# A change to a kernel

A Trainium2 kernel in raw Bass. Each change is traced through the code before it is run; then its result is given, and at the end why.

## The inputs

From the reference program:

~~~python
D_MODEL = 1024
BATCH = 1
SEQ = 256
DEPTH = 2
GRID_W = 64
CTX_LEN = 256
MIX_WIDTH = D_MODEL
RWKV_WIDTH = MIX_WIDTH // 2
CONV_WIDTH = MIX_WIDTH - RWKV_WIDTH
HEAD_SIZE = 64
RWKV_HEADS = RWKV_WIDTH // HEAD_SIZE
DECAY_LORA = 64
ICLR_LORA = 64
GATE_LORA = 128
CONV_K = 3
D_FF = 7 * D_MODEL // 2
N_EXPERTS = 8
TOP_K = 2
N_DENSE = (DEPTH + 1) // 2
N_MOE = DEPTH // 2
DN_ALPHA = (2 * DEPTH) ** 0.25
DN_BETA = (8 * DEPTH) ** -0.25
LN_EPS = 1e-5
GN_EPS = 64e-5
NORM_EPS = 1e-12
PROJ_SIZES = (RWKV_WIDTH, RWKV_WIDTH, RWKV_WIDTH, 2 * DECAY_LORA, 2 * ICLR_LORA, GATE_LORA, CONV_WIDTH, CONV_WIDTH, CONV_WIDTH)
PROJ_COLS = sum(PROJ_SIZES)
SPLIT_IDX = tuple(sum(PROJ_SIZES[:i + 1]) for i in range(len(PROJ_SIZES) - 1))
VALUE_GROUPS = (2, 8)
kernel_name = "hybrid_rwkv7_shortconv_moe_deepnorm_dit"
~~~

The reference program's inputs, by name, type and shape:

~~~text
x: float32 [1, 256, 1024]
c: float32 [1, 1024]
ctx: float32 [1, 256, 1024]
c_ctx: float32 [1024]
w_mod: float32 [2, 1024, 6144]
b_mod: float32 [2, 6144]
w_in: float32 [2, 1024, 3456]
rk_w0: float32 [2, 2, 512]
rk_w2: float32 [2, 2, 64, 512]
rk_a0: float32 [2, 2, 512]
rk_a2: float32 [2, 2, 64, 512]
rk_kk: float32 [2, 512]
rk_ka: float32 [2, 512]
rk_rk: float32 [2, 8, 64]
rk_g2: float32 [2, 128, 512]
rk_lnx_g: float32 [2, 512]
rk_lnx_b: float32 [2, 512]
conv_w: float32 [2, 3, 512]
w_out: float32 [2, 1024, 1024]
ln1_g: float32 [2, 1024]
ln1_b: float32 [2, 1024]
ln2_g: float32 [2, 1024]
ln2_b: float32 [2, 1024]
ffn_w1: float32 [1, 1024, 3584]
ffn_w3: float32 [1, 1024, 3584]
ffn_w2: float32 [1, 3584, 1024]
router_w: float32 [1, 1024, 8]
router_b: float32 [1, 8]
moe_w1: float32 [1, 8, 1024, 3584]
moe_w3: float32 [1, 8, 1024, 3584]
moe_w2: float32 [1, 8, 3584, 1024]
~~~

## The kernel

This version passes the check below. Parts that the changes do not touch are left out, as marked.

~~~python
import concourse.bass as bass
from concourse import mybir
from contextlib import ExitStack
def hybrid_kernel(nc, x, c, ctx, c_ctx, w_mod, b_mod, w_in, rk_w0, rk_w2, rk_a0, rk_a2, rk_kk, rk_ka, rk_rk, rk_g2,
                  rk_lnx_g, rk_lnx_b, conv_w, w_out, ln1_g, ln1_b, ln2_g, ln2_b, ffn_w1, ffn_w3, ffn_w2,
                  router_w, router_b, moe_w1, moe_w3, moe_w2, out):
    fp32 = mybir.dt.float32
    i32 = mybir.dt.int32
    f32r = mybir.dt.float32r
    ALU = mybir.AluOpType
    ACT = mybir.ActivationFunctionType
    AX = mybir.AxisListType
    P = 128
    L = w_mod.shape[0]
    D = x.shape[2]
    KD = D // P
    TC, TL = ctx.shape[1], x.shape[1]
    T = TC + TL
# ... lines 19 to 22 left out
    NT = T // P
    GRID = 64
    FF = ffn_w1.shape[2]
    NE = moe_w1.shape[1]
# ... lines 27 to 30 left out
    UNIT = 2048
    MRING = 7
    MUNIT = 4096
    SLOTS = 96
    CHUNKS = [(c, min(1024, FF - c)) for c in range(0, FF, 1024)]
    BIG = 1.0e6
    es = ExitStack()
    with es:
        def sb(name, shape, dt=fp32):
            return es.enter_context(nc.sbuf_tensor(name, shape, dt))
        sems = {}
        def sem(name):
            if name not in sems:
                sems[name] = es.enter_context(nc.semaphore(name))
            return sems[name]
        def wait(eng, name, value):
            if isinstance(value, int) and value <= 0:
# ... lines 48 to 53 stand in the diff
        tri_c = sb("tri_c", [P, 4, HS])
        above = sb("above", [P, P])
        ident_c = sb("ident_c", [P, HS])
# ... lines 57 to 61 left out
        mc = sb("mc", [P, L, 2, 6 * KD])
# ... lines 63 to 69 left out
        at = 0
# ... lines 71 to 79 left out
        o_hb = o_x + 2 * NP * NT * (P + 1)
        o_mix = o_hb + KD * T
# ... lines 82 to 89 left out
        def area(off, *dims):
            n = 1
            for d in dims:
                n *= d
            assert off + n <= SIZE, (off, n)
            v = arena[:, off:off + n]
            if len(dims) == 1:
                return v
            names = "abcdef"[:len(dims)]
            return v.rearrange(f"p ({' '.join(names)}) -> p {' '.join(names)}", **dict(zip(names, dims)))
# ... lines 100 to 102 left out
        X = area(o_x, KD, T)
# ... lines 104 to 163 left out
        ps = es.enter_context(nc.psum_tensor("bank", [P, 8, 512], fp32))
        bank = [ps[:, i, :] for i in range(8)]
        def pk(b, *dims):
            names = "abcdef"[:len(dims)]
            n = 1
            for d in dims:
                n *= d
            return bank[b][:, 0:n].rearrange(f"p ({' '.join(names)}) -> p {' '.join(names)}", **dict(zip(names, dims)))
# ... lines 172 to 239 left out
        def split_hi(act, i):
# ... lines 241 to 246 left out
            act.activation(split_views(key)[0], slot_view(key), ACT.Copy).then_inc(sem("w_hi"), 1)
        def split_lo(pool, i):
            hi, lo = split_views(splits[i][0])
            pool.wait_ge(sem("w_hi"), i + 1)
            pool.tensor_tensor(lo, slot_view(splits[i][0]), hi, ALU.subtract).then_inc(sem("w_lo"), 1)
# ... lines 252 to 268 left out
        def half(i):
            return slice(HS * i, HS * i + HS)
        def blk(i):
            return slice(32 * i, 32 * i + 32)
# ... lines 273 to 295 left out
        NI = NE + TL * 2 // SLOTS
        NC = len(CHUNKS)
        rw = sb("rw", [P, KD, NE])
        rb = sb("rb", [P, NE])
        o_m = o_ring + 14 * UNIT
        table_at = [o_m + 5888]
        def table(*dims):
            n = 1
            for d in dims:
                n *= d
            v = area(table_at[0], *dims)
            table_at[0] += n
            return v
        logit = table(2, NE)
        top_v = table(2, 8)
        top_i = table(2, 8).bitcast(mybir.dt.uint32)
        top_f = table(2, 8)
# ... lines 313 to 339 stand in the diff
            return MUNIT // (D if kind == "w2" else CHUNKS[s][1])
        def units_of(kind, s):
            n = (CHUNKS[s][1] if kind == "w2" else D) // P // unit_rows((kind, s, 0))
            return [(kind, s, part) for part in range(n)]
        order = []
        for s in range(NC):
# ... lines 346 to 364 left out
        def moe_sp(sp):
            def load(e, i, j):
                kind, s, part = order[j]
                r0, n = P * unit_rows(order[j]) * part, P * unit_rows(order[j])
                if kind == "w2":
                    w, rows, cols = moe_w2, slice(CHUNKS[s][0] + r0, CHUNKS[s][0] + r0 + n), slice(0, D)
                else:
                    w, rows, cols = moe_w1 if kind == "w1" else moe_w3, slice(r0, r0 + n), \
                        slice(CHUNKS[s][0], CHUNKS[s][0] + CHUNKS[s][1])
                src = w[0][bass.ds(e, 1)][0, rows, cols] if e is not None else w[0, 0, rows, cols]
                if i is not None:
                    sp.wait_ge(sem("m_unit"), NU * i + (j - MRING + 1))
                    sp.sem_inc(sem("m_turn"), 1)
                sp.dma_start(moe_slot(j), src.rearrange("(k p) n -> p k n", p=P)) \
                  .then_inc(sem(f"slot{j % MRING}"), 16)
            sp.wait_ge(sem("out_mm"), KD * L)
            for j in range(MRING):
                load(None, None, j)
            sp.wait_ge(sem("items"), 1)
            last = sp.value_load(it_i[0:1, 2 * NI:2 * NI + 1], min_val=NE - 1, max_val=NI - 1)
            with sp.Fori(0, last) as i:
                e = sp.value_load(it_i[0:1, bass.ds(i, 1)], min_val=0, max_val=NE - 1)
                for j in range(MRING, NU):
                    load(e, i, j)
                e1_ = sp.value_load(it_i[0:1, bass.ds(i + 1, 1)], min_val=0, max_val=NE - 1)
                for j in range(MRING):
                    load(e1_, i + 1, j)
# ... lines 392 to 397 stand in the diff
                    act.wait_ge(sem("xtkT"), 2 * t + h + 1)
# ... lines 399 to 404 stand in the diff
                    act.activation(XG[:, 4 * r:4 * r + 4, :], pk(r, 4, SLOTS), ACT.Copy).then_inc(sem("m_xg"), 1)
            def gate_rows(i, s):
                act.wait_ge(sem("m_tr"), NC * i + s + 1)
                src, n = turned(4, s)
                act.activation(GT[:, 0:n], src, ACT.Copy).then_inc(sem("m_gt"), 1)
            def item(i, more):
                for s in range(NC):
                    act.wait_ge(sem("m_unit"), NU * i + place[units_of("w1", s)[-1]] + 1)
                    act.wait_ge(sem("m_g"), NC * i + s + 1)
                    for src, cols in spans(0, s):
                        ins = act.activation(SGM[:, cols], src, ACT.Sigmoid)
# ... lines 416 to 429 stand in the diff
            with act.Fori(0, last) as i:
                item(i, True)
            item(last, False)
            ln_act(3, slice(TC, T), 1, "ln2g", "ln2b")
            for t in range(2):
                for h in range(2):
                    n = 2 * t + h
                    act.wait_ge(sem("outT"), n + 1)
                    ins = act.activation(OUTT[:, t, 512 * h:512 * h + 512], bank[n][:], ACT.Copy)
            ins.then_inc(sem("fin"), 1)
        def moe_dve(dve, ln_dve, modulate, link):
            modulate(1, 3, 3, 4, (1,), ("ln_x", 2 * KD), False)
# ... lines 442 to 455 stand in the diff
            dve.wait_ge(sem("router_mm"), 1)
            dve.wait_ge(sem("router_load"), 32)
            link(tt(logit, pk(0, 2, NE), rb[:, None, :].to_broadcast([P, 2, NE]), ALU.add))
# ... lines 459 to 462 left out
            tt(gw[:, 0, :], top_v[:, :, 1], top_v[:, :, 0], ALU.subtract).then_inc(sem("gate_d"), 1)
            for n in range(2):
                for t in range(2):
                    link(ts(one_hot[:, n, t], io[:, 0:NE], top_f[:, t, n:n + 1], None, ALU.is_equal))
            tt(chosen, one_hot[:, 0], one_hot[:, 1], ALU.add).then_inc(sem("chosen"), 1)
            dve.wait_ge(sem("rank_mm"), 1)
# ... lines 469 to 552 stand in the diff
            mm = nc.tensor.matmul
            pe.wait_ge(sem("router_load"), 32)
            pe.wait_ge(sem("h_ready"), 4 * KD)
            for t in range(2):
                for k in range(KD):
                    ins = mm(pk(0, 2, NE)[:, t], HB[:, k, TC + P * t:TC + P * (t + 1)], rw[:, k, :], start=(k == 0),
                             stop=(k == KD - 1))
            ins.then_inc(sem("router_mm"), 1)
            for t in range(2):
                for h in range(2):
                    wait(pe, "xtk", 2 * t + h - 1)
                    for k in range(4):
                        ins = nc.tensor.transpose(bank[1 + h][:, k * P:(k + 1) * P],
                                                  HB[:, 4 * h + k, TC + P * t:TC + P * (t + 1)], ident)
                    ins.then_inc(sem("xtkT"), 1)
            pe.wait_ge(sem("chosen"), 1)
            ps = pk(3, 3, NE)
            mm(ps[:, 0], above[:], chosen[:, 0], start=True, stop=True)
            mm(ps[:, 1], above[:], chosen[:, 1], start=True, stop=False)
# ... lines 572 to 603 stand in the diff
                        mm(bank[b][64 * h + 32 * c:64 * h + 32 * c + 32, 0:n // 2], xa[:, 32 * c:32 * c + 32],
                           w[:, n // 2 * h:n // 2 * (h + 1)], start=first, stop=last)
                for q in range(4):
                    ins = mm(bank[b + 1][blk(q), 0:n // 4], xb, w[:, n // 4 * q:n // 4 * (q + 1)], start=first, stop=last)
# ... lines 608 to 611 left out
            def hidden(i, kind, s):
                pe.wait_ge(sem("m_s" if kind == "w1" else "m_g"), NC * i + s + 1)
                k = 0
                for u in units_of(kind, s):
                    wait_slot(i, place[u])
                    for r in range(unit_rows(u)):
                        ins = tiled(0 if kind == "w1" else 2, CHUNKS[s][1], XG[:, k, 0:NS_A], XG[:, k, NS_A:SLOTS],
                                    moe_slot(place[u])[:, r], k == 0, k == KD - 1)
                        k += 1
# ... lines 621 to 632 stand in the diff
                ins.then_inc(sem("m_tr"), 1)
            def down(i, s):
                pe.wait_ge(sem("m_gt"), NC * i + s + 1 + 1)
                if s == 0:
                    pe.wait_ge(sem("m_ys"), i + 1)
# ... lines 638 to 640 left out
                for u in units_of("w2", s):
                    wait_slot(i, place[u])
                    for r in range(unit_rows(u)):
                        h, q = f // na, f // nb
                        ins = tiled(6, D, GT[:, f % na, NS_A * h:NS_A * h + NS_A], GT[:, na + f % nb, NS_B * q:NS_B * q + NS_B],
                                    moe_slot(place[u])[:, r], s == 0 and f == 0, s == NC - 1 and f == n // P - 1)
                        f += 1
                    ins.then_inc(sem("m_unit"), 1)
            def item(i, more):
                pe.wait_ge(sem("m_xg"), 2 * i + 2)
                for s in range(NC):
# ... lines 652 to 670 stand in the diff
                if more:
                    gather(i + 1)
                down(i, NC - 1)
            gather(0)
            pe.wait_ge(sem("items"), 1)
            last = pe.value_load(it_i[0:1, 2 * NI:2 * NI + 1], min_val=NE - 1, max_val=NI - 1)
# ... lines 677 to 684 stand in the diff
                    n = 2 * t + h
                    for k in range(4):
                        if t == 0:
                            pe.wait_ge(sem("ln_x"), 3 * KD + 4 * h + k + 1)
                        ins = nc.tensor.transpose(bank[n][:, k * P:(k + 1) * P], X[:, 4 * h + k, TC + P * t:TC + P * (t + 1)],
                                                  ident)
# ... lines 691 to 693 left out
        def _(sp):
            for i, (src, nk, nm, _) in enumerate(units):
                if i >= RING:
                    for free in units[i - RING][3]:
                        wait(sp, *free)
                for l in range(L):
                    if i == index[("out", l, 0)]:
                        sp.wait_ge(sem("y_done"), YTOT[l])
                        sp.wait_ge(sem("state_done"), UTOT[l])
                key = [k for k, v in index.items() if v == i][0]
                sp.dma_start(slot_view(key), src).then_inc(sem(f"slot{i % RING}"), 16)
            moe_sp(sp)
            sp.wait_ge(sem("fin"), 1)
            sp.dma_start(out[0].rearrange("(t p) d -> p t d", p=P), area(o_mix, 2, D)).then_inc(sem("out_dma"), 16)
            sp.wait_ge(sem("out_dma"), 16)
        @block.gpsimd
        def _(pool):
            pc = [0]
            def link(ins):
                pc[0] += 1
                ins.then_inc(sem("pool_chain"), 1)
                pool.wait_ge(sem("pool_chain"), pc[0])
# ... lines 716 to 736 left out
            for i, (base, cm, st) in enumerate(((-1, -1, 1), (-1, 1, -1), (0, -1, 1), (0, 1, -1))):
                v = tri[:, i, :]
                link(nc.gpsimd.memset(v, 1.0))
                ins = nc.gpsimd.affine_select(out=v, in_=v, compare_op=ALU.is_ge, fill=0.0, base=base,
# ... lines 741 to 743 left out
            for i in range(2):
                link(nc.gpsimd.tensor_copy(tri_c[half(i)], tri[half(i), :, half(i)]))
            for d in range(2):
                for i in range(2):
                    link(nc.gpsimd.tensor_tensor(level_c[half(i), d], level[half(i), :, half(i)],
                                                 tri[half(i), d:d + 1, half(i)].to_broadcast([HS, 6, HS]), ALU.mult))
            pool.sem_inc(sem("consts"), 1)
            for l in range(L):
                wait(pool, *(("xT", KD) if l == 0 else ("mix_lo", KD * l)))
                nc.gpsimd.memset(w2z, 0.0).then_inc(sem("zeroed"), 1)
                for u in range((NCT + 1) // 2):
                    split_lo(pool, split_of["in", l, u])
                pool.wait_ge(sem("q_in"), l + 1)
                nc.gpsimd.tensor_tensor(Qflat, Qflat, qm[:].unsqueeze(2).to_broadcast([P, 2 * NP * NT, P + 1]),
                                        ALU.subtract).then_inc(sem("q_done"), 1)
# ... lines 759 to 763 left out
                for st in range(8):
                    d, cn = st // 4, 8 * l + st
                    for k in range(6):
                        for q in range(2):
# ... lines 768 to 776 left out
                            nc.gpsimd.tensor_tensor(w["LM"][:, k], w["LC"],
                                                    level_c[:, d, k, None].to_broadcast([P, 4, HS]), ALU.mult) \
# ... lines 779 to 783 left out
                for i, k in enumerate(list(range(NP, KD)) + list(range(NP))):
                    if i == NP:
                        split_lo(pool, split_of["out", l, 0])
                    pool.wait_ge(sem("mix_hi"), KD * l + i + 1)
                    nc.gpsimd.tensor_tensor(HL[k][:, rtok], MIX[:, k, rtok], HH[k][:, rtok], ALU.subtract) \
                        .then_inc(sem("mix_lo"), 1)
                for i in range(split_of["out", l, 0] + 1, split_of["in", 1, 0] if l == 0 else len(splits)):
# ... lines 791 to 796 stand in the diff
                if l:
                    wait(act, "par_T", l)
                srcs = [(b_mod[l], "b_mod"), (rk_w0[l], "w0"), (rk_a0[l], "a0"), (rk_kk[l], "kk"), (rk_ka[l], "ka"),
# ... lines 800 to 812 left out
            act.dma_start(xrows[:, 0:TC // P, :], ctx[0].rearrange("(t p) d -> p t d", p=P)).then_inc(sem("x_load"), 16)
            act.dma_start(xrows[:, TC // P:NT, :], x[0].rearrange("(t p) d -> p t d", p=P)).then_inc(sem("x_load"), 16)
# ... lines 815 to 817 left out
            for k in range(KD):
                act.wait_ge(sem("xT"), k + 1)
                act.activation(X[:, k, :], bank[k % 4][:], ACT.Copy).then_inc(sem("xT_act"), 1)
            def mod_rows(m):
                wait(act, "mod_mm", 8 + KD * m)
                wait(act, "mod_T", m)
                act.activation(mrow[:], bank[mod_bank[m]][:], ACT.Copy).then_inc(sem("mod_rows"), 1)
            def ln_act(n, tok, l, g, b):
                for k in range(KD):
# ... lines 827 to 829 left out
                    act.activation(SQ[:, k % 2, tok], X[:, k, tok], ACT.Square).then_inc(sem("ln_sq"), 1)
# ... lines 831 to 836 left out
            def hi_parts(n):
                for k in range(KD):
                    act.wait_ge(sem("h_ready"), KD * n + k + 1)
                    act.activation(HH[k][:, :], HT[:, k % 2], ACT.Copy).then_inc(sem("h_hi"), 1)
            mod_rows(0)
            for l in range(L):
# ... lines 843 to 849 left out
                for ct in range(NCT):
# ... lines 851 to 864 left out
                    if ct == 2:
                        act.wait_ge(sem("xa"), 2 * l + 1)
                        act.dma_start(x_store, X).then_inc(sem("x_out"), 16)
# ... lines 868 to 906 left out
                def corner(st, q):
# ... lines 908 to 912 left out
                    act.activation(lc, sc[:, :, :, 0:HS], ACT.Copy).then_inc(sem("act_lc"), 1)
                def turned(st, q):
                    cn = 8 * l + st
                    act.wait_ge(sem("pe_tk"), 2 * cn + q + 1)
                    act.activation(wk[q]["BK"][cn % 2], pk(4 * q + 3, 4, P), ACT.Copy).then_inc(sem("act_tab"), 1)
                def product(st, k):
                    cn = 8 * l + st
                    for q in range(2):
                        act.wait_ge(sem("pe_x"), (5 * cn + k - 1) * 2 + q + 1)
                        act.activation(wk[q]["XT"], ps[:, 4 * q:4 * q + 2, 0:2 * P], ACT.Copy).then_inc(sem("act_xs"), 1)
                def z_in(st, z, q):
                    act.wait_ge(sem("pe_zi"), 4 * (8 * l + st) + 2 * z + q + 1)
                    act.activation(wk[q]["ZI"], ps[:, 4 * q + 2:4 * q + 4, 2 * P:3 * P], ACT.Copy).then_inc(sem("act_zi"), 1)
                def z_out(st, z, q):
                    i = z if st < 4 else 1 - z
                    act.wait_ge(sem("pe_z"), 4 * (8 * l + st) + 2 * z + q + 1)
                    act.activation(wk[q]["ZS"][half(i)].rearrange("s h p n -> s h (p n)"),
                                   ps[half(i), 4 * q + 2:4 * q + 4, 3 * P:4 * P], ACT.Copy).then_inc(sem("act_z"), 1)
                def turned_last(st, q):
                    act.wait_ge(sem("pe_tt"), 2 * (8 * l + st) + q + 1)
                    act.activation(wk[q]["TF"], ps[:, 4 * q:4 * q + 2, P:2 * P], ACT.Copy).then_inc(sem("act_t5"), 1)
# ... lines 934 to 936 left out
                for t in range(NT):
                    act.wait_ge(sem("vT"), NT * l + t + 1)
                    act.activation(VTK[:, t], pk(t, NP, P), ACT.Copy).then_inc(sem("vtok"), 1)
# ... lines 940 to 944 left out
                for st in range(8):
# ... lines 946 to 956 left out
                    elif st == 6:
                        act.wait_ge(sem("x_out"), 16 * (l + 1))
                        act.wait_ge(sem("ex"), 8 * (l + 1))
                        act.dma_start(X, x_store).then_inc(sem("x_in"), 16)
                    if st == 7:
                        act.wait_ge(sem("conv"), NP * (l + 1))
                        for k in range(NP, KD):
                            act.activation(HH[k][:, LTOK(l)], MIX[:, k, LTOK(l)], ACT.Copy).then_inc(sem("mix_hi"), 1)
# ... lines 965 to 998 left out
                for k in range(NP):
                    act.wait_ge(sem("mix"), NP * l + k + 1)
                    act.activation(HH[k][:, rtok], MIX[:, k, rtok], ACT.Copy).then_inc(sem("mix_hi"), 1)
# ... lines 1002 to 1004 left out
                if l == 0:
                    s0 = split_of[("w1", 0, 0)]
                    split_hi(act, s0)
                    split_hi(act, s0 + 1)
                ln_act(2 * l, LTOK(l), l, "ln1g", "ln1b")
                if l == 0:
                    hi_parts(1)
                    NG = FF // 256
                    for j, ((kind, _, g), _) in enumerate(splits[s0:s0 + 3 * NG]):
                        if kind == "w1":
                            for f in (2 * g, 2 * g + 1):
# ... lines 1016 to 1020 left out
                        elif kind == "w3":
                            for f in (2 * g, 2 * g + 1):
                                act.wait_ge(sem("ffn_g"), f + 1)
                                wait(act, "ffn_y", KD * (g - 1))
                                act.activation(GH[f % 4], FP[:, f % 2], ACT.Copy).then_inc(sem("ffn_ghi"), 1)
# ... lines 1026 to 1032 left out
        def _(dve):
            ch = [0]
            def link(ins):
                ch[0] += 1
                ins.then_inc(sem("dve_chain"), 1)
                dve.wait_ge(sem("dve_chain"), ch[0])
# ... lines 1039 to 1044 left out
            def params(l):
                dve.wait_ge(sem("par_T"), l + 1)
                link(nc.vector.tensor_copy(par[:, l, :], bank[4][:, 0:P]))
                nc.vector.tensor_scalar(one_ka[:, l, :], par[:, l, COLS["ka"]:COLS["ka"] + NP], -1.0, 1.0,
                                        ALU.mult, ALU.add).then_inc(sem("par"), 1)
# ... lines 1050 to 1070 left out
            def h_lo(n, k):
                dve.wait_ge(sem("h_hi"), KD * n + k + 1)
                nc.vector.tensor_tensor(HL[k][:, :], HT[:, k % 2], HH[k][:, :], ALU.subtract).then_inc(sem("h_lo"), 1)
            def modulate(l, n, shift, scale, streams, first, cut_):
# ... lines 1075 to 1091 left out
                nc.vector.tensor_scalar(X[:, :, tok], X[:, :, tok], ALPHA, None, ALU.mult).then_inc(sem("xa"), 1)
            def ln_dve(n, tok):
# ... lines 1094 to 1098 left out
                nc.vector.tensor_scalar(RSTD[:, tok], bank[5][:, tok], LN_EPS, None, ALU.add).then_inc(sem("ln_ve"), 1)
# ... lines 1100 to 1102 left out
                for k in range(KD):
                    nc.vector.tensor_tensor(X[:, k, tok], X[:, k, tok], RSTD[:, tok], ALU.mult).then_inc(sem("ln_norm"), 1)
            mod_cols(0)
            dve.wait_ge(sem("consts"), 2)
            for l in range(L):
# ... lines 1108 to 1110 left out
                def conv(j):
                    stt = nc.vector.scalar_tensor_tensor
# ... lines 1113 to 1115 left out
                    rows = [(m[:, TC:T].rearrange("p (r w) -> p r w", w=GRID),
# ... lines 1117 to 1125 left out
                for ct in range(NCT):
# ... lines 1127 to 1137 left out
                    if 0 <= ct - 16 < 2 * NP:
# ... lines 1139 to 1146 left out
                        if i == 2 * NP - 1:
# ... lines 1148 to 1150 left out
                            nc.vector.tensor_tensor(qt[:], Qflat[:, :, P], qm[:], ALU.subtract).then_inc(sem("q_in"), 1)
# ... lines 1152 to 1186 left out
                dve.sem_inc(sem("prep_done"), 1)
# ... lines 1188 to 1227 left out
                        nc.vector.tensor_tensor(wk[q]["T"][cn % 2], wk[q]["T"][cn % 2],
                                                ident_c[:, None].to_broadcast([P, 4, HS]), ALU.add) \
                            .then_inc(sem("dve_t0"), 1)
                def level_t(st, k):
                    cn = 8 * l + st
                    for q in range(2):
# ... lines 1234 to 1241 left out
                        nc.vector.tensor_tensor(t_, t_, u_, ALU.add).then_inc(sem("dve_t"), 1)
# ... lines 1243 to 1327 left out
                for j in range(NP):
                    dve.wait_ge(sem("gn_mm"), NP * l + j + 1)
                    nc.vector.scalar_tensor_tensor(out=Y[:, j, rtok], in0=bank[j % 2][:, rtok], scalar=-1.0 / HS,
                                                   in1=Y[:, j, rtok], op0=ALU.mult, op1=ALU.add).then_inc(sem("gn_d"), 1)
# ... lines 1332 to 1360 left out
                if l == 0:
                    modulate(0, 1, 3, 4, (0, 1), ("ln_x", 0), True)
                    def acc(g):
                        for m in range(KD):
# ... lines 1365 to 1368 left out
                            else:
                                if m == 0:
                                    wait(dve, "ffn_acc", KD * g)
                                nc.vector.tensor_tensor(FACC[:, m], FACC[:, m], src, ALU.add).then_inc(sem("ffn_acc"), 1)
# ... lines 1373 to 1406 left out
        def _(pe):
            mm, mm_t = nc.tensor.matmul, nc.tensor.transpose
            pe.wait_ge(sem("consts"), 1)
            pe.wait_ge(sem("c_load"), 32)
            nc.tensor.transpose(bank[5][:, 0:2 * KD], crow, ident[0:2 * KD, 0:2 * KD]).then_inc(sem("c_T"), 1)
            wait(pe, "par_load", 13 * 16)
            nc.tensor.transpose(bank[4][:, 0:P], par_rows, ident).then_inc(sem("par_T"), 1)
            pe.wait_ge(sem("x_load"), 32)
            for k in range(KD):
# ... lines 1416 to 1418 left out
                ins.then_inc(sem("xT"), 1)
            pe.wait_ge(sem("par"), 1)
            wait(pe, "par_load", 2 * 13 * 16)
            nc.tensor.transpose(bank[4][:, 0:P], par_rows, ident).then_inc(sem("par_T"), 1)
            def mod_first():
                pe.wait_ge(sem("c_silu"), 1)
                for u in range(8):
# ... lines 1426 to 1428 left out
                    q, half = u % 4, u // 4
# ... lines 1430 to 1463 left out
            for l in range(L):
                n_act = 5 * NP + 3
                for ct in range(NCT):
# ... lines 1467 to 1469 left out
                    tok, col = CTOK(l, ct), slice((ct % 2) * P, (ct % 2 + 1) * P)
# ... lines 1471 to 1481 left out
                    if (ct - 10) % 3 == 0 and 0 <= (ct - 10) // 3 < NP:
# ... lines 1483 to 1486 left out
                        mm(bank[4 + j % 2][:], heads, tmp_k(j), start=True, stop=True).then_inc(sem("kk_mm"), 1)
# ... lines 1488 to 1706 left out
                for j in range(NP):
                    if j >= 2:
                        wait(pe, "gn_d", NP * l + j - 1)
                    mm(bank[j % 2][:, rtok], heads, Y[:, j, rtok], start=True, stop=True).then_inc(sem("gn_mm"), 1)
                for j in range(NP):
# ... lines 1712 to 1714 left out
                    mm(bank[2 + j % 2][:, rtok], heads, RSQ[:, j, rtok], start=True, stop=True).then_inc(sem("gn_vmm"), 1)
# ... lines 1716 to 1728 left out
                for ct in range(KD):
# ... lines 1730 to 1732 left out
                    col = slice((ct % 2) * P, (ct % 2 + 1) * P)
                    if ct >= 4:
                        wait(pe, "z", 2 * KD * l + ct - 3)
                    for i in range(KD):
                        k = (NP + i) % KD
                        if ct == 0:
                            pe.wait_ge(sem("mix_lo"), KD * l + i + 1)
# ... lines 1740 to 1743 left out
                if l == 0:
                    NG = FF // 256
                    s0 = split_of[("w1", 0, 0)]
                    for key, _ in splits[s0:s0 + 3 * NG]:
# ... lines 1748 to 1750 left out
                        if kind == "w2":
                            wait(pe, "ffn_glo", 2 * g + 2)
                            for m in range(KD):
                                wait(pe, "ffn_acc", KD * g + m - 2)
                                col = slice(m * P, (m + 1) * P)
# ... lines 1756 to 1761 left out
                        for f in (2 * g, 2 * g + 1):
                            wait(pe, "ffn_s" if kind == "w1" else "ffn_g", f - 1)
                            col = slice((f % 2) * P, (f % 2 + 1) * P)
# ... lines 1765 to 1794 left out
~~~

## The check

Each version is built for the chip and then run in the instruction-level simulator with its race detector on. The run must end, and the outputs must be finite and agree with the reference within bounds. A version can fail by a data race, a semaphore race, a deadlock, NaN or inf, wrong values, a read of memory that it has not written, or a refusal by the build. The simulator fills memory that was never written with NaN and refuses most reads of bytes that still belong to an earlier tile.

## Change 1, to the kernel above

~~~diff
--- before.py
+++ after.py
@@ -48,6 +48,9 @@
                 return
             eng.wait_ge(sem(name), value)
         x_store = nc.dram_tensor("x_store", [P, KD, T], fp32).ap()
+        n_slots = (NE + TL * 2 // SLOTS) * SLOTS
+        slot_x = nc.dram_tensor("slot_x", [n_slots, D], fp32).ap()
+        slot_y = nc.dram_tensor("slot_y", [n_slots, D], fp32).ap()
         mean_w = sb("mean_w", [P, P])
         keep = sb("keep", [P, 3, P])
         ident, heads, ones_t = keep[:, 0, :], keep[:, 1, :], keep[:, 2, :]
@@ -313,27 +316,25 @@
         one_hot = table(2, 2, NE)
         gw = table(4, 2)
         chosen = table(2, NE)
-        gate = table(2, NE)
-        rank = table(3, 2, NE)
+        rank = table(2, NE)
+        slot_f = table(4)
+        slot_i = table(4).bitcast(i32)
         io_i = table(P).bitcast(i32)
         io = table(P)
-        io_slot = table(2 * P)
-        it_n = table(4, NE)[0:1]
+        it_n = table(4, NE)
         it_ge = table(2, NI, NE)[0:1]
         it_f = table(4, NI)[0:1]
         it_i = table(3 * NI)[0:1].bitcast(i32)
         XTK = area(o_mix, 2, D)
-        FA = area(o_mix + 2048, KD, TL)
-        OUTT = area(o_mix, 2, D)
+        OUTT = area(o_hb, 2, D)
         NS_A, NS_B = 64, 32
         GSM = area(o_m, 768)
         SGM = area(o_m + 768, 768)
         GT = area(o_m + 1536, 6, P)
         YS = area(o_m + 2304, 768)
         XG = area(o_m + 3072, KD, SLOTS)
-        SEL = area(o_m + 3840, 2, 2 * P)
-        SG = area(o_m + 4352, 2, 2 * P)
-        SGT = area(o_m + 4864, 2 * TL)
+        XR = area(o_m + 3840, D)[0:SLOTS]
+        YG = area(o_mix, 2, 2, D)
         assert o_ring + MRING * MUNIT <= o_m and table_at[0] <= o_ln, (table_at, o_ln)
         def unit_rows(u):
             kind, s, _ = u
@@ -392,6 +393,20 @@
             e = sp.value_load(it_i[0:1, bass.ds(last, 1)], min_val=0, max_val=NE - 1)
             for j in range(MRING, NU):
                 load(e, last, j)
+        def moe_pool(pool):
+            pool.wait_ge(sem("slots"), 1)
+            pool.wait_ge(sem("xtk"), 4)
+            for n in range(2):
+                for t in range(2):
+                    at = bass.IndirectOffsetOnAxis(ap=slot_i[:, 2 * n + t:2 * n + t + 1], axis=0)
+                    nc.gpsimd.indirect_dma_start(slot_x, at, XTK[:, t], None).then_inc(sem("slot_x"), 16)
+            pool.wait_ge(sem("items"), 1)
+            last = pool.value_load(it_i[0:1, 2 * NI:2 * NI + 1], min_val=NE - 1, max_val=NI - 1)
+            pool.wait_ge(sem("m_yo"), 96 * last + 97)
+            for t in range(2):
+                for n in range(2):
+                    at = bass.IndirectOffsetOnAxis(ap=slot_i[:, 2 * n + t:2 * n + t + 1], axis=0)
+                    nc.gpsimd.indirect_dma_start(YG[:, n, t], None, slot_y, at).then_inc(sem("slot_y"), 16)
         def moe_act(act, ln_act):
             for t in range(2):
                 for h in range(2):
@@ -399,6 +414,15 @@
                     act.activation(XTK[:, t, 512 * h:512 * h + 512], bank[1 + h][:], ACT.Copy).then_inc(sem("xtk"), 1)
             act.wait_ge(sem("gate_d"), 1)
             act.activation(gw[:, 1, :], gw[:, 0, :], ACT.Exp).then_inc(sem("gate_e"), 1)
+            def rows(i):
+                act.dma_start(XR, slot_x.rearrange("(i s) d -> i s d", s=SLOTS)[bass.ds(i, 1)][0]).then_inc(sem("m_xr"), 16)
+            def results(i):
+                y = slot_y.rearrange("(i s) d -> i s d", s=SLOTS)[bass.ds(i, 1)][0]
+                for h in range(2):
+                    act.dma_start(y[0:NS_A, 512 * h:512 * h + 512], YS[NS_A * h:NS_A * h + NS_A, 0:512]) \
+                       .then_inc(sem("m_yo"), 16)
+                for q in range(4):
+                    act.dma_start(y[NS_A:SLOTS, 256 * q:256 * q + 256], YS[blk(q), 512:768]).then_inc(sem("m_yo"), 16)
             def gather(i):
                 for r in range(2):
                     act.wait_ge(sem("m_ga"), 2 * i + r + 1)
@@ -416,14 +440,20 @@
                     ins.then_inc(sem("m_sig"), 1)
                     if s:
                         gate_rows(i, s - 1)
-                    if s == 2:
-                        act.wait_ge(sem("m_sgT"), i + 1 + 1)
-                        act.activation(SGT, bank[4][:], ACT.Copy).then_inc(sem("m_sgt"), 1)
+                    if s == 1 and more:
+                        rows(i + 1)
                 gate_rows(i, NC - 1)
                 if more:
                     gather(i + 1)
                 act.wait_ge(sem("m_unit"), NU * i + NU)
+                act.wait_ge(sem("m_yo"), 96 * i + 1)
                 act.activation(YS, ps[:, 6:8, :].rearrange("p b n -> p (b n)")[:, 0:768], ACT.Copy).then_inc(sem("m_ys"), 1)
+                act.wait_ge(sem("m_ys"), i + 1 + 1)
+                results(i)
+            act.sem_inc(sem("m_yo"), 1)
+            act.sem_inc(sem("m_ys"), 1)
+            act.wait_ge(sem("slot_x"), 64)
+            act.dma_start(XR, slot_x[0:SLOTS]).then_inc(sem("m_xr"), 16)
             gather(0)
             act.wait_ge(sem("items"), 1)
             last = act.value_load(it_i[0:1, 2 * NI:2 * NI + 1], min_val=NE - 1, max_val=NI - 1)
@@ -442,14 +472,6 @@
             tt, ts = nc.vector.tensor_tensor, nc.vector.tensor_scalar
             dve.wait_ge(sem("iota"), 1)
             link(nc.vector.tensor_copy(io, io_i))
-            nc.vector.tensor_copy(io_slot[:, 0:P].rearrange("p (a n) -> p a n", a=2),
-                                  io[:, None, 0:NS_A].to_broadcast([P, 2, NS_A]))
-            nc.vector.tensor_copy(io_slot[:, P:2 * P].rearrange("p (a n) -> p a n", a=4),
-                                  io[:, None, NS_A:SLOTS].to_broadcast([P, 4, NS_B])).then_inc(sem("iota"), 1)
-            dve.wait_ge(sem("iota"), 2)
-            nc.vector.memset(FA[:], 0.0).then_inc(sem("m_fa"), 1)
-            nc.vector.memset(YS, 0.0).then_inc(sem("m_ys"), 1)
-            nc.vector.memset(SGT, 0.0).then_inc(sem("m_sgt"), 1)
             dve.sem_inc(sem("m_s"), 1)
             dve.sem_inc(sem("m_g"), 1)
             dve.sem_inc(sem("m_gt"), 1)
@@ -469,84 +491,58 @@
             dve.wait_ge(sem("chosen"), 1)
             stt = nc.vector.scalar_tensor_tensor
             ps = pk(3, 3, NE)
-            link(stt(out=rank[:, 0], in0=ps[:, 0:2], scalar=1.0, in1=chosen, op0=ALU.add, op1=ALU.mult))
-            link(ts(rank[:, 1], rank[:, 0], -1.0 - SLOTS, None, ALU.add))
-            link(ts(rank[:, 2], rank[:, 0], -1.0 - 2 * SLOTS, None, ALU.add))
-            link(ts(rank[:, 0], rank[:, 0], -1.0, None, ALU.add))
-            for t in range(2):
-                ins = ts(SEL[:, t], io_slot, rank[:, 0, t, 0:1], None, ALU.is_equal)
-            ins.then_inc(sem("m_sel"), 1)
+            link(stt(out=rank, in0=ps[:, 0:2], scalar=1.0, in1=chosen, op0=ALU.add, op1=ALU.mult))
+            link(ts(it_n[:, 0], ps[:, 2], float(SLOTS), 1.0, ALU.is_gt, ALU.add))
+            link(stt(out=it_n[:, 0], in0=ps[:, 2], scalar=float(2 * SLOTS), in1=it_n[:, 0], op0=ALU.is_gt, op1=ALU.add))
+            link(nc.vector.tensor_tensor_scan(it_n[:, 1], ones_t[:, 0:NE], it_n[:, 0], 0.0, ALU.mult, ALU.add))
+            link(tt(it_n[:, 2], it_n[:, 1], it_n[:, 0], ALU.subtract))
+            link(ts(it_n[:, 2], it_n[:, 2], float(SLOTS), -1.0, ALU.mult, ALU.add))
+            link(tt(rank, rank, it_n[:, 2:3, :].to_broadcast([P, 2, NE]), ALU.add))
+            for n in range(2):
+                link(tt(one_hot[:, n], one_hot[:, n], rank, ALU.mult))
+            link(nc.vector.tensor_reduce(out=slot_f, in_=one_hot.rearrange("p n t e -> p (n t) e"), axis=AX.X, op=ALU.add))
+            nc.vector.tensor_copy(slot_i, slot_f).then_inc(sem("slots"), 1)
             dve.wait_ge(sem("gate_e"), 1)
             link(ts(gw[:, 2, :], gw[:, 1, :], 1.0, None, ALU.add))
             link(nc.vector.reciprocal(gw[:, 2, :], gw[:, 2, :]))
             link(tt(gw[:, 3, :], gw[:, 1, :], gw[:, 2, :], ALU.mult))
-            link(tt(gate, one_hot[:, 0], gw[:, 2, :].unsqueeze(2).to_broadcast([P, 2, NE]), ALU.mult))
-            link(tt(one_hot[:, 1], one_hot[:, 1], gw[:, 3, :].unsqueeze(2).to_broadcast([P, 2, NE]), ALU.mult))
-            link(tt(gate, gate, one_hot[:, 1], ALU.add))
-            link(ts(it_n[:, 0], ps[0:1, 2], float(SLOTS), 1.0, ALU.is_gt, ALU.add))
-            link(stt(out=it_n[:, 0], in0=ps[0:1, 2], scalar=float(2 * SLOTS), in1=it_n[:, 0], op0=ALU.is_gt, op1=ALU.add))
-            link(nc.vector.tensor_tensor_scan(it_n[:, 1], ones_t[0:1, 0:NE], it_n[:, 0], 0.0, ALU.mult, ALU.add))
             link(tt(it_ge[:, 0], io[0:1, 0:NI].unsqueeze(2).to_broadcast([1, NI, NE]),
-                    it_n[:, 1:2, :].to_broadcast([1, NI, NE]), ALU.is_ge))
-            link(tt(it_ge[:, 1], it_ge[:, 0], it_n[:, 0:1, :].to_broadcast([1, NI, NE]), ALU.mult))
+                    it_n[0:1, 1:2, :].to_broadcast([1, NI, NE]), ALU.is_ge))
+            link(tt(it_ge[:, 1], it_ge[:, 0], it_n[0:1, 0:1, :].to_broadcast([1, NI, NE]), ALU.mult))
             link(nc.vector.tensor_reduce(out=it_f[:, 0], in_=it_ge[:, 0], axis=AX.X, op=ALU.add))
             link(nc.vector.tensor_reduce(out=it_f[:, 1], in_=it_ge[:, 1], axis=AX.X, op=ALU.add))
             link(ts(it_f[:, 0], it_f[:, 0], float(NE - 1), None, ALU.min))
             link(tt(it_f[:, 1], io[0:1, 0:NI], it_f[:, 1], ALU.subtract))
             link(ts(it_f[:, 1], it_f[:, 1], 2.0, None, ALU.min))
             link(stt(out=it_f[:, 2], in0=it_f[:, 1], scalar=float(2 * NE), in1=it_f[:, 0], op0=ALU.mult, op1=ALU.add))
-            link(ts(it_f[:, 3], it_n[:, 1, NE - 1:NE].to_broadcast([1, NI]), -1.0, None, ALU.add))
+            link(ts(it_f[:, 3], it_n[0:1, 1, NE - 1:NE].to_broadcast([1, NI]), -1.0, None, ALU.add))
             link(nc.vector.tensor_copy(it_i[:, 0:NI], it_f[:, 0]))
             link(nc.vector.tensor_copy(it_i[:, NI:2 * NI], it_f[:, 2]))
             nc.vector.tensor_copy(it_i[:, 2 * NI:3 * NI], it_f[:, 3]).then_inc(sem("items"), 1)
             dve.wait_ge(sem("items"), 1)
-            dve.wait_ge(sem("xtk"), 4)
-            rank_f = rank.rearrange("p b t e -> p (b t e)")
-            gate_f = gate.rearrange("p t e -> p (t e)")
-            def select(i):
-                col = dve.value_load(it_i[0:1, bass.ds(i + NI, 1)], min_val=0, max_val=5 * NE - 1)
-                for t in range(2):
-                    ins = ts(SEL[:, t], io_slot, rank_f[:, bass.ds(col + NE * t, 1)], None, ALU.is_equal)
-                ins.then_inc(sem("m_sel"), 1)
-            def weigh(i):
-                e = dve.value_load(it_i[0:1, bass.ds(i, 1)], min_val=0, max_val=NE - 1)
-                dve.wait_ge(sem("m_sel"), i + 1)
-                for t in range(2):
-                    ins = ts(SG[:, t], SEL[:, t], gate_f[:, bass.ds(e + NE * t, 1)], None, ALU.mult)
-                ins.then_inc(sem("m_sg"), 1)
-            def scatter_add(i, half):
-                for r in (2 * half, 2 * half + 1):
-                    m = (0, 4, 2, 6)[r]
-                    dve.wait_ge(sem("m_sc"), 4 * i + r + 1)
-                    tt(FA[:, m:m + 2], FA[:, m:m + 2], pk(4 + r % 2, 2, TL), ALU.add).then_inc(sem("m_fa"), 1)
-            def item(i, more):
-                dve.wait_ge(sem("m_sgT"), i + 1)
-                weigh(i)
+            def item(i):
                 for s in range(NC):
                     dve.wait_ge(sem("m_sig"), NC * i + s + 1)
                     for src, cols in spans(0, s):
                         ins = tt(SGM[:, cols], SGM[:, cols], src, ALU.mult)
                     ins.then_inc(sem("m_s"), 1)
-                    if s == 0:
-                        scatter_add(i, 0)
                     dve.wait_ge(sem("m_unit"), NU * i + place[units_of("w3", s)[-1]] + 1)
                     dve.wait_ge(sem("m_s"), NC * i + s + 1 + 1)
                     for src, cols in spans(2, s):
                         ins = tt(GSM[:, cols], SGM[:, cols], src, ALU.mult)
                     ins.then_inc(sem("m_g"), 1)
-                    if s == 0:
-                        scatter_add(i, 1)
-                    if s == 1 and more:
-                        select(i + 1)
             last = dve.value_load(it_i[0:1, 2 * NI:2 * NI + 1], min_val=NE - 1, max_val=NI - 1)
             with dve.Fori(0, last) as i:
-                item(i, True)
-            item(last, False)
-            scatter_add(last + 1, 0)
-            scatter_add(last + 1, 1)
-            dve.wait_ge(sem("m_fa"), 4 * last + 8 + 1)
+                item(i)
+            item(last)
+            for t in range(2):
+                dve.wait_ge(sem("slot_y"), 64)
+                link(ts(YG[:, 0, t], YG[:, 0, t], gw[:, 2, t:t + 1], None, ALU.mult))
+                stt(out=YG[:, 0, t], in0=YG[:, 1, t], scalar=gw[:, 3, t:t + 1], in1=YG[:, 0, t], op0=ALU.mult, op1=ALU.add) \
+                    .then_inc(sem("m_fa"), 1)
             for m in range(KD):
-                stt(out=X[:, m, TC:T], in0=FA[:, m], scalar=mc[:, 1, 1, 5 * KD + m:5 * KD + m + 1],
+                dve.wait_ge(sem("m_sc"), m // 2 + 1)
+                stt(out=X[:, m, TC:T], in0=pk(m // 2, 2, TL)[:, m % 2], scalar=mc[:, 1, 1, 5 * KD + m:5 * KD + m + 1],
                     in1=X[:, m, TC:T], op0=ALU.mult, op1=ALU.add).then_inc(sem("z"), 1)
             ln_dve(3, slice(TC, T))
         def moe_pe(pe, ln_pe):
@@ -572,32 +568,13 @@
             mm(ps[:, 1], ones_t, chosen[:, 0], start=False, stop=True)
             mm(ps[:, 2], ones_t, chosen[:, 0], start=True, stop=False)
             mm(ps[:, 2], ones_t, chosen[:, 1], start=False, stop=True).then_inc(sem("rank_mm"), 1)
-            pe.wait_ge(sem("xtk"), 4)
-            pe.sem_inc(sem("m_sgT"), 1)
             def gather(i):
-                pe.wait_ge(sem("m_sel"), i + 1)
+                pe.wait_ge(sem("m_xr"), 16 * (i + 1))
                 for r in range(2):
                     for k in range(4):
-                        for t in range(2):
-                            ins = mm(pk(r, 4, SLOTS)[:, k], XTK[:, t, (4 * r + k) * P:(4 * r + k + 1) * P],
-                                     SEL[:, t, NS_A:NS_A + SLOTS], start=(t == 0), stop=(t == 1))
+                        c = (4 * r + k) * P
+                        ins = nc.tensor.transpose(pk(r, 4, SLOTS)[:, k], XR[:, c:c + P], ident[0:SLOTS, 0:SLOTS])
                     ins.then_inc(sem("m_ga"), 1)
-            def scatter(i, half):
-                if half == 0:
-                    pe.wait_ge(sem("m_ys"), i + 1)
-                    pe.wait_ge(sem("m_sgt"), i + 1)
-                    pe.wait_ge(sem("m_gt"), NC * i + 1)
-                else:
-                    pe.wait_ge(sem("m_fa"), 4 * i + 2 + 1)
-                for k in range(2):
-                    for b in range(2):
-                        rows, c = slice(64 * b, 64 * b + 64), P * (2 * half + k)
-                        mm(pk(4 + b, 2, TL)[:, k], YS[rows, c:c + P], SGT[rows, 0:TL], start=True, stop=False)
-                    for b in range(2):
-                        rows, c = blk(2 * b + half), 512 + P * k
-                        ins = mm(pk(4 + b, 2, TL)[:, k], YS[rows, c:c + P], SGT[rows, TL:2 * TL], start=False, stop=True)
-                        if k:
-                            ins.then_inc(sem("m_sc"), 1)
             def tiled(b, n, xa, xb, w, first, last):
                 for h in range(2):
                     for c in range(2):
@@ -621,12 +598,7 @@
                     ins.then_inc(sem("m_unit"), 1)
             def turn(i, s):
                 pe.wait_ge(sem("m_g"), NC * i + s + 1 + 1)
-                if s == 0:
-                    pe.wait_ge(sem("m_fa"), 4 * i + 4 + 1)
-                else:
-                    pe.wait_ge(sem("m_gt"), NC * i + s + 1)
-                if s == 2:
-                    pe.wait_ge(sem("m_sgt"), i + 1 + 1)
+                pe.wait_ge(sem("m_gt"), NC * i + s + 1)
                 dst, n = turned(4, s)
                 for f in range(n):
                     ins = nc.tensor.transpose(dst[:, f], GSM[:, f * P:(f + 1) * P], ident)
@@ -652,19 +624,7 @@
                     hidden(i, "w1", s)
                     if s:
                         turn(i, s - 1)
-                    else:
-                        scatter(i, 0)
                     hidden(i, "w3", s)
-                    if s == 0:
-                        scatter(i, 1)
-                    if s == 2:
-                        pe.wait_ge(sem("m_sg"), i + 1)
-                        pe.wait_ge(sem("m_gt"), NC * i + 2 + 1)
-                        for f in range(2):
-                            for t in range(2):
-                                ins = nc.tensor.transpose(bank[4][:, TL * f + t * P:TL * f + (t + 1) * P],
-                                                          SG[:, t, f * P:(f + 1) * P], ident)
-                        ins.then_inc(sem("m_sgT"), 1)
                     if s:
                         down(i, s - 1)
                 turn(i, NC - 1)
@@ -677,8 +637,13 @@
             with pe.Fori(0, last) as i:
                 item(i, True)
             item(last, False)
-            scatter(last + 1, 0)
-            scatter(last + 1, 1)
+            for m in range(KD):
+                for t in range(2):
+                    pe.wait_ge(sem("m_fa"), t + 1)
+                    ins = nc.tensor.transpose(pk(m // 2, 2, TL)[:, m % 2, t * P:(t + 1) * P], YG[:, 0, t, m * P:(m + 1) * P],
+                                              ident)
+                if m % 2:
+                    ins.then_inc(sem("m_sc"), 1)
             ln_pe(3, slice(TC, T))
             for t in range(2):
                 for h in range(2):
@@ -791,6 +756,7 @@
                     split_lo(pool, i)
             pool.wait_ge(sem("mix"), NP * L)
             nc.gpsimd.iota(io_i, [[1, P]], base=0, channel_multiplier=0).then_inc(sem("iota"), 1)
+            moe_pool(pool)
         @block.scalar
         def _(act):
             def load_params(l):
~~~

### Trace

1. The hunks in order.
 - New DRAM tensors `slot_x` and `slot_y`, each [13*96 = 1248, 1024].
 - Tables: `gate` and `io_slot` go, `rank` shrinks, `slot_f` and `slot_i` appear, `it_n` covers all partitions.
 - Areas: `FA`, `SEL`, `SG`, `SGT` go. `XR` is at o_m+3840, `YG` at o_mix, and `OUTT` moves from o_mix to o_hb.
 - `moe_pool`: four indirect scatters (`slot_x`), then four indirect gathers (`slot_y`).
 - ACT: `rows`, `results`, semaphores `m_xr`, `m_yo`, `m_ys`.
 - DVE: slot numbers, then a weighted sum of gathered rows, then X updated from PSUM banks 0 to 3.
 - PE: `gather` transposes `XR`; `scatter` goes; final transposes of `YG[:, 0]` into banks 0 to 3.
 - Pool block: calls `moe_pool`.

2. Space. `XR` spans o_m+3840 to o_m+4864, below the tables at o_m+5888. `XG` ends at 3072+8*96 = 3840, so the two only touch. `YG` takes 4096 floats from o_mix, the span that `XTK` and `FA` took together. `OUTT` takes 2048 floats from o_hb, and `o_mix = o_hb + KD * T` is 4096 floats further on. `OUTT` and `YG` are therefore disjoint.

3. Slot arithmetic. `rank = (ps + 1) * chosen` gives r+1 for a chosen expert. `it_n[:, 1]` is the inclusive scan of items per expert, `it_n[:, 2]` becomes 96*(items before) - 1. The sum is 96*base + r. With an expert of 2 items first, expert 1's row 0 gets 1+192-1 = 192. Multiplying by `one_hot[:, n]` and reducing over e leaves one value, and index 2*n+t matches the offset slices in `moe_pool`. Each DVE step from `rank` to `slot_f` is linked. The numbers are unique, so no scatter index repeats.

4. Scatter ordering. Pool waits `slots` and `xtk` 4 before reading `slot_i` and `XTK`. ACT waits `slot_x` 64, the total of four DMAs, so no partial count can pass. Then `XR` loads, `m_xr` reaches 16, and PE waits 16*(i+1). For i=0 that is 16, for i=1 it is 32, for the last it is 16*(last+1). The load for i+1 is issued in ACT's s == 1 of item i, after `m_unit` for w1 of that item. PE executes that after `gather(i)`, so `XR` has been read. This overwrite is ordered.

5. Are unfilled slots a hazard? 512 assignments enter at least 8*96 = 768 slots, so some `slot_x` rows are read unwritten by `act.dma_start(XR, ...)`. Such a row becomes a column of `XG`, stationary in the hidden matmuls, and so its own output row. Transposes move it between axes; it lands in a `slot_y` row whose number no token holds. Through data-moving transposes it does not reach the gathered rows. A zero multiplied by NaN would spread if the transpose were computed as a plain product, and a check on intermediate values could also stop here. The Trainium skill's TensorE page gives transposes their own `transpose_mode` but does not say how NaN behaves. This stays a real risk, but not one the printed lines settle.

6. Result stores. `m_yo` starts at 1 by ACT's `sem_inc`, each item adds six DMAs of 16, i.e. 96. Before copying into `YS`, item i waits 96*i+1: 1, 97, ..., 96*last+1, always every DMA issued so far. After the copy, `m_ys` >= i+2 holds once that copy completes (initial 1 plus i+1). Pool waits 96*last+97, all stores landed. The stores cover columns 512*h for 64 rows from partitions 64*h, and 256*q for 32 rows from `blk(q)`: all 96 rows by 1024 columns. PE's `down` at s == 0 waits `m_ys` i+1: 1 for the first, met by `sem_inc`. No cycle appears.

7. `YG` over `XTK`. The gathers are issued after `m_yo` is full, which follows ACT's wait on `slot_x` 64, so the `XTK` reads are over. DVE waits `slot_y` 64, the total. The multiply by `gw[:, 2]` is linked before the `stt` that adds `gw[:, 3]` times row 1. Scalars are [P,1], legal. The ordering closes.

8. PSUM at the end. PE transposes into banks 0 to 3 after `m_fa`, which follows DVE's last item reads of banks 0 to 3. DVE waits `m_sc` m//2+1, signalled after both m of a bank are written, so PE has then moved to the next bank. `turn` needs `m_gt` NC*i+s+1: 1 at the start, already given. The removed `m_sgt` and `m_sgT` waits guarded `SG`, `SGT` and the bank 4 turn from one to the other, and their users left with them.

9. `OUTT`, the moved name. Who writes it: `act.activation(OUTT[:, t, 512 * h:512 * h + 512], bank[n][:], ACT.Copy)`, four copies, the last raising `fin`. These now land at o_hb. Who reads the result: in the sync block, outside every hunk, `sp.dma_start(out[0].rearrange("(t p) d -> p t d", p=P), area(o_mix, 2, D))`. Before the change o_mix was `OUTT`. Now o_mix through o_mix+2047 is `YG[:, 0, 0]` and `YG[:, 0, 1]`.

10. What does that DMA carry? Does anything copy `OUTT` back to o_mix? In the printed tail `fin` follows the four copies, and sync waits `fin` then stores. The last writer of o_mix is DVE's `stt(out=YG[:, 0, t], ...)`, the gated expert sum. It lacks the mc factor, the residual X and the last layer norm. The shape [P, 2, D] fits, so nothing refuses it. The read follows `fin` through PE's `m_fa` waits, so it is ordered and finite, with the wrong contents for all 256 rows, on every schedule.

11. Weighing. Step 10 is certain from printed lines: the output is the unnormalised expert mixture, while the finished rows sit unused at o_hb. Step 5 could surface earlier as NaN or an unwritten read, depending on how the simulator treats the DRAM rows. No race or deadlock was found. The forecast is finite but wrong values, with the padding rows as the main rival.

Verdict before the run: it gives wrong values (chance of passing: 3 in 100).

### Result

The version produced NaN or inf.

~~~text
NonfiniteError: slot_x has 61440 nan elements, 62.5%
~~~

## Trying a fix

Step 5 names the fault: 61440 at 62.5% means 98304 elements checked, the 96 by 1024 of the first `XR` load, with 60 rows unwritten. `slot_x` must be zeroed before the scatters, covering every item. Step 10's store from `o_mix` is a second fault, mended too.

~~~diff
--- before.py
+++ after.py
@@ -395,4 +395,5 @@
                 load(e, last, j)
         def moe_pool(pool):
+            pool.wait_ge(sem("slot_x"), 32 * NI)
             pool.wait_ge(sem("slots"), 1)
             pool.wait_ge(sem("xtk"), 4)
@@ -409,4 +410,8 @@
                     nc.gpsimd.indirect_dma_start(YG[:, n, t], None, slot_y, at).then_inc(sem("slot_y"), 16)
         def moe_act(act, ln_act):
+            act.wait_ge(sem("m_ys"), 1)
+            for i in range(NI):
+                for a, b in ((0, 768), (768, D)):
+                    act.dma_start(slot_x[SLOTS * i:SLOTS * (i + 1), a:b], YS[0:SLOTS, 0:b - a]).then_inc(sem("slot_x"), 16)
             for t in range(2):
                 for h in range(2):
@@ -452,6 +457,5 @@
                 results(i)
             act.sem_inc(sem("m_yo"), 1)
-            act.sem_inc(sem("m_ys"), 1)
-            act.wait_ge(sem("slot_x"), 64)
+            act.wait_ge(sem("slot_x"), 32 * NI + 64)
             act.dma_start(XR, slot_x[0:SLOTS]).then_inc(sem("m_xr"), 16)
             gather(0)
@@ -473,4 +477,5 @@
             dve.wait_ge(sem("iota"), 1)
             link(nc.vector.tensor_copy(io, io_i))
+            nc.vector.memset(YS, 0.0).then_inc(sem("m_ys"), 1)
             dve.sem_inc(sem("m_s"), 1)
             dve.sem_inc(sem("m_g"), 1)
@@ -670,5 +675,5 @@
             moe_sp(sp)
             sp.wait_ge(sem("fin"), 1)
-            sp.dma_start(out[0].rearrange("(t p) d -> p t d", p=P), area(o_mix, 2, D)).then_inc(sem("out_dma"), 16)
+            sp.dma_start(out[0].rearrange("(t p) d -> p t d", p=P), OUTT).then_inc(sem("out_dma"), 16)
             sp.wait_ge(sem("out_dma"), 16)
         @block.gpsimd
~~~

`YS` is zeroed where the passing kernel did it, and its increment replaces ACT's initial `m_ys`. Twenty-six stores fill all 1248 rows; Pool waits 416 before scattering and ACT waits 480 before loading `XR` or rewriting `YS`. The output store now reads `OUTT`. The new counts are the risk, along with any later fault in the gather or final sum, which the first run never reached. No cycle of waits shows, so a pass is likely. Chance of passing: 82 in 100.

The patched version stopped with an error in the simulator.

~~~text
RuntimeError: Attempt to update semaphore #136 slot_x in software dma but it must start at 0 and instead its value is 416
~~~

### A second try, on top of the first

The run shows that the first patch fell short, not that its cause was wrong: the simulator stopped before any finding on the padding rows. The 26 zeroing stores raise `slot_x` to 26*16 = 416 from the ACT queue. Pool then issues its first `indirect_dma_start` into `slot_x` with the same semaphore, and a software DMA demands a semaphore that is still 0. The line at fault is the first patch's `.then_inc(sem("slot_x"), 16)` on the zero stores. Their count needs a semaphore used by no Pool DMA. `m_yo` serves: only ACT's stores raise it, and counting the zero stores there also replaces the `sem_inc` that made it start at 1 before its first DMA. Its later waits then shift from an offset of 1 to 416.

~~~diff
--- before.py
+++ after.py
@@ -395,5 +395,5 @@
                 load(e, last, j)
         def moe_pool(pool):
-            pool.wait_ge(sem("slot_x"), 32 * NI)
+            pool.wait_ge(sem("m_yo"), 32 * NI)
             pool.wait_ge(sem("slots"), 1)
             pool.wait_ge(sem("xtk"), 4)
@@ -404,5 +404,5 @@
             pool.wait_ge(sem("items"), 1)
             last = pool.value_load(it_i[0:1, 2 * NI:2 * NI + 1], min_val=NE - 1, max_val=NI - 1)
-            pool.wait_ge(sem("m_yo"), 96 * last + 97)
+            pool.wait_ge(sem("m_yo"), 96 * last + 96 + 32 * NI)
             for t in range(2):
                 for n in range(2):
@@ -413,5 +413,5 @@
             for i in range(NI):
                 for a, b in ((0, 768), (768, D)):
-                    act.dma_start(slot_x[SLOTS * i:SLOTS * (i + 1), a:b], YS[0:SLOTS, 0:b - a]).then_inc(sem("slot_x"), 16)
+                    act.dma_start(slot_x[SLOTS * i:SLOTS * (i + 1), a:b], YS[0:SLOTS, 0:b - a]).then_inc(sem("m_yo"), 16)
             for t in range(2):
                 for h in range(2):
@@ -452,10 +452,9 @@
                     gather(i + 1)
                 act.wait_ge(sem("m_unit"), NU * i + NU)
-                act.wait_ge(sem("m_yo"), 96 * i + 1)
+                act.wait_ge(sem("m_yo"), 96 * i + 32 * NI)
                 act.activation(YS, ps[:, 6:8, :].rearrange("p b n -> p (b n)")[:, 0:768], ACT.Copy).then_inc(sem("m_ys"), 1)
                 act.wait_ge(sem("m_ys"), i + 1 + 1)
                 results(i)
-            act.sem_inc(sem("m_yo"), 1)
-            act.wait_ge(sem("slot_x"), 32 * NI + 64)
+            act.wait_ge(sem("slot_x"), 64)
             act.dma_start(XR, slot_x[0:SLOTS]).then_inc(sem("m_xr"), 16)
             gather(0)
~~~

`slot_x` and `slot_y` are now raised by Pool's DMAs alone and start at 0. `m_yo` reaches 416 before the scatters, and result stores come only after ACT has seen `slot_x` at 64, so no wait can be filled early. Item i waits 96*i+416 and Pool finally 96*last+512, each the exact total issued. The remaining risk is a fault in the item loop or the final gather that no run has reached yet. Chance of passing: 83 in 100.

The patched version passed the check.

The pass confirms the zeroing, the counts and the store of `OUTT` together; no run tested them singly, and the patched version was not run on a chip. The fault is cured and the change kept. ACT's `XTK` copies now wait for `m_ys`, and Pool's scatters for 416. In the second cause, "only ACT's stores raise it" was false before that patch: ACT's `sem_inc` raised `m_yo` too.

## Why change 1 failed

The stated check decides: memory never written holds NaN, and a semaphore wait cannot fill padding. Before the change, `gather` multiplied `XTK` by `SEL`, both fully written, so padding became zero. A semaphore must be 0 when a software DMA first updates it. A moved result must move its reader.

Harm on a chip from the padding is unclear: the printed lines do not say what unwritten DRAM holds there, padding is never gathered, yet `XR` and `GSM` pass identity transposes. The store from `o_mix` would put wrong values in the output there whatever the padding holds.

The trace in hindsight. Step 5 had the place and the right bound, 512 rows against at least 768 slots, but left it as "a real risk, but not one the printed lines settle". It followed the NaN onward to the output and made the risk depend on transpose behaviour. The stated check needed only the block loads, which read whole blocks whose padding no printed line writes. Since every expert owns an item and 512 is below 768, some load must meet NaN on any routing.

Step 11 then ranked the output fault first, although the sync block's store waits on `fin`, long after the first `XR` load. The ranking should have followed execution order.

The fault in steps 9 and 10 stands by the code: `area(o_mix, 2, D)` is stored while the result lies in `OUTT` at o_hb. The patched version lacks it, since it stores `OUTT`. No run of the failing version reached it. Step 10's word "finite", and step 11's forecast of finite values, were therefore wrong for this check: the run stops before that store.

To carry over. When a change routes rows through a new DRAM buffer by indirect scatter and reads it back in fixed blocks, compare rows written with rows read. Under this check, any padding row that a block load reads needs a writer ordered before that load, whether or not its result is used.
